# A change to a kernel

A Trainium2 kernel in Tile. Each change is traced through the code before it is run; then its result is given, and at the end why.

## The inputs

From the reference program:

~~~python
D_MODEL = 1024
BATCH = 1
SEQ = 2048
DEPTH = 2
DEC_BATCH = 1
DEC_SEQ = 64
PAST_LEN = 1024
CHUNK = 64
Q_BLOCK = 128
ROPE_THETA = 500000.0
RMS_EPS = 1e-6
NEG_INF = -1e30
N_AB_LAYERS = (DEPTH + 1) // 2
N_C_LAYERS = DEPTH // 2
A_HEADS = 8
A_NOPE = 64
A_ROPE = 32
A_QK = A_NOPE + A_ROPE
A_V = 64
A_Q_RANK = 384
A_KV_RANK = 256
A_WIDTH = A_HEADS * A_V
A_SCALE = A_QK ** -0.5
B_HEADS = 8
B_HEAD_DIM = 64
B_WIDTH = B_HEADS * B_HEAD_DIM
B_PAST_CHUNKS = 8
B_BAND = B_PAST_CHUNKS * CHUNK
B_MAX_REL = 128
B_SCALE = B_HEAD_DIM ** -0.5
C_HEADS = 16
C_KV_HEADS = 2
C_GROUP = C_HEADS // C_KV_HEADS
C_HEAD_DIM = 64
C_WIDTH = C_HEADS * C_HEAD_DIM
C_WINDOW = 128
C_PAST_CHUNKS = C_WINDOW // CHUNK
C_ROT = C_HEAD_DIM // 4
C_SCALE = C_HEAD_DIM ** -0.5
AB_SIZES = (A_Q_RANK, A_KV_RANK, A_ROPE, A_WIDTH, B_WIDTH, B_WIDTH, B_WIDTH, B_WIDTH)
AB_IN = A_Q_RANK + A_KV_RANK + A_ROPE + A_WIDTH + 4 * B_WIDTH
C_IN = 2 * C_WIDTH + 2 * C_KV_HEADS * C_HEAD_DIM
~~~

The reference program's inputs, by name, type and shape:

~~~text
x_prompt: float32 [1, 2048, 1024]
x_sample: float32 [1, 64, 1024]
cache_a_ckv: float32 [1, 1, 1024, 256]
cache_a_krope: float32 [1, 1, 1024, 32]
cache_b_k: float32 [1, 1, 512, 8, 64]
cache_b_v: float32 [1, 1, 512, 8, 64]
cache_c_k: float32 [1, 1, 128, 2, 64]
cache_c_v: float32 [1, 1, 128, 2, 64]
ab_pre_norm: float32 [1, 1024]
ab_post_norm: float32 [1, 1024]
ab_w_in: float32 [1, 1024, 3232]
ab_q_norm: float32 [1, 384]
ab_kv_norm: float32 [1, 256]
ab_w_uq: float32 [1, 384, 768]
ab_w_ukv: float32 [1, 256, 1024]
ab_rel_bias: float32 [1, 8, 257]
ab_w_out: float32 [1, 1024, 1024]
c_pre_norm: float32 [1, 1024]
c_post_norm: float32 [1, 1024]
c_w_in: float32 [1, 1024, 2304]
c_sinks: float32 [1, 16]
c_w_out: float32 [1, 1024, 1024]
~~~

## The kernel

This version passes the check below. Parts that the changes do not touch are left out, as marked.

~~~python
from contextlib import ExitStack
import concourse.bass as bass
import concourse.tile as tile
from concourse import mybir
from concourse._compat import with_exitstack
F32 = mybir.dt.float32
F32R = mybir.dt.float32r
I32 = mybir.dt.int32
AF = mybir.ActivationFunctionType
ALU = mybir.AluOpType
AX = mybir.AxisListType
PSUM = bass.MemoryType.PSUM
DRAM = bass.MemoryType.DRAM
SEQ, DS, PAST, DM = 2048, 64, 1024, 1024
T = SEQ + DS
TK = T + PAST
# ... lines 17 to 30 left out
def tok_tiles(c0, n):
    r = []
    o = 0
    while o < n:
# ... lines 35 to 39 left out
    nb = -(-w // most)
# ... lines 41 to 51 left out
def kernel_body(ctx, tc, a, o, upto=5):
    nc = tc.nc
    S = K()
    dma = nc.sync.dma_start
    def f(x):
        return x.bitcast(F32)
# ... lines 58 to 60 left out
    sG = scratch("sG", [1024, T])
    sQA = [scratch(f"sQA{i}", [512, T]) for i in range(2)]
    sQR = [scratch(f"sQR{i}", [8, 32, T]) for i in range(2)]
    sKA = [scratch(f"sKA{i}", [512, TK]) for i in range(2)]
    sKR = scratch("sKR", [128, TK])
    sVA = scratch("sVA", [8, SEQ, 128])
    sVS = scratch("sVS", [PAST + DS, 512])
    sQB = [scratch(f"sQB{i}", [512, SEQ]) for i in range(2)]
    sKB = [scratch(f"sKB{i}", [512, SEQ]) for i in range(2)]
    sVB = scratch("sVB", [8, SEQ, 128])
    sM = scratch("sM", [512, T])
    sMB = scratch("sMB", [512, T])
    sH = scratch("sH", [T, 1024])
    sKC = scratch("sKC", [128, 2, 2, T])
    sVC = scratch("sVC", [17 * 128, 256])
    sQC = [scratch(f"sQC{i}", [16, 64, T]) for i in range(2)]
    sGC = scratch("sGC", [1024, T])
# ... lines 78 to 80 left out
    qbs = const.tile([128, 4, DS], F32, name="qbs")
    kbs = const.tile([128, 4, DS], F32, name="kbs")
    vbs = const.tile([DS, 512], F32, name="vbs")
    small = ctx.enter_context(tc.tile_pool(name="small", bufs=4))
    def pools(st, side):
        def pool(name, bufs, space=None):
            if space is not None:
                return st.enter_context(tc.tile_pool(name=name, bufs=bufs, space=space, reuse_waits="tile"))
            return st.enter_context(tc.tile_pool(name=name, bufs=bufs, side=side, reuse_waits="tile"))
# ... lines 90 to 138 left out
        for t0, off, r in tok_tiles(c0, n):
# ... lines 140 to 154 left out
    def phase1():
        with ExitStack() as st:
# ... lines 157 to 166 left out
            def x_chunk(c0, n):
                return norm_chunk(px, xin, pt, lambda t0, r: a["x_prompt"][t0:t0 + r] if t0 < SEQ else a["x_sample"],
# ... lines 169 to 208 left out
            def ckv(W, X, c0, n, cT, base):
                krs = ev.tile([128, 512], F32R, name="ev")
                for t0, off, r in tok_tiles(c0, n):
# ... lines 212 to 231 left out
                    dst_c, dst_k = (o[2], o[3]) if t0 < SEQ else (o[8], o[9])
                    q0 = t0 if t0 < SEQ else 0
# ... lines 234 to 240 left out
            def cached(W):
                for half in range(2):
# ... lines 243 to 255 left out
                    dma(sKR[:, T + half * 512:T + half * 512 + 512], f(krs))
                    ukv(W, cT, 0, T + half * 512, 512)
                    for i in range(4):
                        ukv_v(W, cT, i * 128, None, 128, DS + half * 512 + i * 128)
# ... lines 260 to 304 left out
            def vb(W, X, c0, n, h0):
                for t0, off, r in tok_tiles(c0, n):
                    p = pm.tile([128, 512], F32, name="pm")
                    mm3(p[:r, :256], lambda x, k: X[:, x, k, off:off + r], lambda y, k: W[:, y, k, :], KT)
                    if t0 < SEQ:
# ... lines 310 to 312 left out
                    if SEQ - 512 <= t0 < SEQ:
                        e = ev.tile([128, 256], F32, name="ev")
                        copy(e, p[:, :256])
                        dma(o[5][t0 - SEQ + 512:t0 - SEQ + 640, h0 * 64:h0 * 64 + 256], e)
            def rows_out(p, w, row0, dst, c0):
                pass
            def fs(W, X, jj, c0, n, kind, j):
# ... lines 320 to 327 left out
                m = min(n, SEQ - c0)
# ... lines 329 to 332 left out
                if kind == "k" and c0 + n > SEQ - 512:
                    s0 = max(c0, SEQ - 512)
                    e = ev.tile([128, 512], F32, name="ev")
                    copy(e[:, :n - (s0 - c0)], p[:, s0 - c0:n])
                    for t0, off, r in tok_tiles(s0, c0 + n - s0):
# ... lines 338 to 341 left out
                        if t0 < SEQ:
                            dst = o[4][t0 - SEQ + 512:t0 - SEQ + 512 + r]
# ... lines 344 to 360 left out
            for hf in range(2):
# ... lines 362 to 370 left out
                for t0, off, r in tok_tiles(hb, HLEN[hf]):
                    ukv_v(W, cT, off, t0, r, 0 if t0 >= SEQ else None)
# ... lines 373 to 391 left out
    def phase2():
        with ExitStack() as st:
            pool = pools(st, "right")
            one, hd, qp = pool("one2", 1), pool("hd", 2), pool("qp2", 3)
            pp, ppt, ot, sc = pool("pp", 6), pool("ppt", 6), pool("ot", 2), pool("sc", 3)
            ps_s, ps_t, ps_o = pool("ps_s", 4, space=PSUM), pool("ps_t", 3, space=PSUM), pool("ps_o", 1, space=PSUM)
            KR = one.tile([128, TK], F32R, name="KR")
            mask = one.tile([128, 576], F32, name="mask")
            nc.gpsimd.memset(mask, 0.0)
            nc.gpsimd.memset(mask[0:64, 512:576], NEG)
            def load_head(h):
                H = K()
# ... lines 404 to 415 left out
                H.VS = hd.tile([128, 9, 64], F32, name="VS")
                dma(H.VS[:, 0:8], sVS[0:1024, r0:r0 + 64].rearrange("(b p) x -> p b x", p=128))
                dma(H.VS[:64, 8], sVS[1024:1088, r0:r0 + 64])
                return H
            def load_q(H, q0, n):
                Q = qp.tile([128, 3, 256], F32R, name="Q")
                r0 = H.h * 64
                for half in range(2):
                    for s in range(2):
                        dma(f(Q[half * 64:half * 64 + 64, s, :n]), sQA[half ^ s][r0:r0 + 64, q0:q0 + n])
                for qd in range(4):
                    dma(f(Q[qd * 32:qd * 32 + 32, 2, :n]), sQR[qd % 2][H.h, :, q0:q0 + n])
                return Q
            class Unit:
                def __init__(self, h, i):
# ... lines 431 to 434 left out
                    if self.sample:
                        self.r, self.k0, self.w = DS, SEQ, DS + PAST
                        self.Q, self.qo = load_q(self.H, SEQ, DS), 0
                        self.rsum = rs[:DS, 16, h % 2:h % 2 + 1]
                    else:
                        if i % 2 == 0:
                            self.H.Q = load_q(self.H, i * 128, 256)
                        self.r, self.k0, self.w = 128, 0, (i + 1) * 128
                        self.Q, self.qo = self.H.Q, (i % 2) * 128
# ... lines 444 to 448 left out
                def score(self, j):
# ... lines 450 to 452 left out
                    for x in range(3):
                        rhs = (self.H.KA if x < 2 else KR)[:, self.k0 + o0:self.k0 + o0 + n]
                        nc.tensor.matmul(s[:r, :n], self.Q[:, x, self.qo:self.qo + r], rhs, start=(x == 0), stop=(x == 2))
# ... lines 456 to 463 left out
                def exp(self, j):
                    if j == 0:
                        self.P = pp.tile([128, 2048], F32, name="P")
                        self.se = sc.tile([128, 4], F32, name="se", bufs=6) if self.nb > 1 else None
                    o0, n = self.parts[j]
                    r = self.r
                    acc = self.rsum if self.nb == 1 else self.se[:r, j:j + 1]
                    nc.scalar.activation(self.P[:r, o0:o0 + n], self.s.pop(j)[:r, :n], AF.Exp, bias=self.m[:r, 6:7],
                                         accum_out=acc)
# ... lines 473 to 479 left out
                def turn(self, b0):
                    i, e = self.i, self.i % 2
                    if e == 0:
                        self.H.PT[b0] = ppt.tile([128, 2, 4, 256], F32R, name="PT")
                    elif b0 not in self.H.PT:
                        self.H.PT[b0] = ppt.tile([128, 2, 4, 256], F32R, name="PT")
                        nc.gpsimd.memset(f(self.H.PT[b0][:, :, 0, 0:128]), 0.0)
                    PT = self.H.PT[b0]
# ... lines 488 to 493 left out
                    def low():
# ... lines 495 to 499 left out
                    if e == 1:
                        self.H.PT.pop(b0)
                    return low
            avq, late, extra = [], [], []
            accs = {}
            def av(task):
                h, i, b0, cnt, PT = task
                H = heads[h]
                if b0 == 0 and i % 4 == 1:
                    accs[h] = ps_o.tile([128, 2, 256], F32, name="acc")
                acc = accs[h]
                for b in range(cnt):
                    for x in range(2):
                        nc.tensor.matmul(acc[:, (i // 2) % 2], H.V[:, b0 + b], PT[:, x, b], start=(b0 + b == 0 and x == 0),
                                         stop=(b0 + b == i and x == 1))
                if b0 + cnt == i + 1 and i % 4 == 3:
                    OT = state[h // 2][0]
                    orow = slice((h % 2) * 64, (h % 2) * 64 + 64)
                    def evac():
                        tbm = sc.tile([64, 512], F32, name="tbm", bufs=2)
                        copy(tbm, acc[64:128].rearrange("p a q -> p (a q)"))
                        nc.vector.tensor_tensor(OT[orow, (i - 3) * 128:(i + 1) * 128],
                                                acc[0:64].rearrange("p a q -> p (a q)"), tbm, op=ALU.add)
                    late.append(evac)
            def sample_av(H, P):
                PT = ppt.tile([128, 9, DS], F32, name="PT")
                for b0, nb in ((0, 8), (8, 1)):
                    t = ps_t.tile([128, 8, DS], F32, name="t")
                    kk = 128 if nb == 8 else 64
                    for b in range(nb):
                        nc.tensor.transpose(t[:kk, b], P[:DS, (b0 + b) * 128:(b0 + b) * 128 + kk], ident[:DS, :DS])
                    copy(PT[:kk, b0:b0 + nb], t[:kk, :nb])
                acc = ps_o.tile([128, 2, 256], F32, name="acc")
                for b in range(9):
                    kk = 128 if b < 8 else 64
                    nc.tensor.matmul(acc[:64, 0, :DS], H.VS[:kk, b], PT[:kk, b], start=(b == 0), stop=(b == 8))
                return acc
            def finish(hp, OT, rs):
                ri = sc.tile([128, 17, 2], F32, name="ri", bufs=2)
                def piece(b0):
# ... lines 540 to 542 left out
                    c0, c1 = b0 * 128, min(T, (b0 + nb) * 128)
                    G = ot.tile([128, 512], F32, name="G")
                    dma(G[:, :c1 - c0], sG[hp * 128:hp * 128 + 128, c0:c1])
# ... lines 546 to 552 left out
                    nc.gpsimd.tensor_tensor(OT[:, c0:c1], OT[:, c0:c1], G[:, :c1 - c0], op=ALU.mult)
# ... lines 554 to 560 left out
            def open_step(st_):
                h, blocks = st_
                if blocks[0] == 0:
                    if h == 0:
                        heads[0] = load_head(0)
                    if h % 2 == 0:
                        state[h // 2] = (ot.tile([128, T], F32, name="OT"), sc.tile([128, 17, 2], F32, name="rsum", bufs=2))
# ... lines 568 to 570 left out
                return [Unit(h, i) for i in blocks]
            cur = open_step(steps[0])
            with tc.manual_schedule(engines={mybir.EngineType.PE, mybir.EngineType.DVE, mybir.EngineType.Activation}):
                for u in cur:
                    for j in range(u.nb):
                        u.score(j)
                for n in range(len(steps)):
                    nxt = open_step(steps[n + 1]) if n + 1 < len(steps) else []
                    for u in cur:
                        for j in range(u.nb):
                            u.exp(j)
                        u.sums()
                    pend, late = late, []
                    S_ = [(u, j) for u in nxt for j in range(u.nb)]
                    T_ = [(u, b0) for u in cur for b0 in u.groups()]
# ... lines 586 to 588 left out
                    while js < ns or jt < nt:
                        if js < ns and (jt >= nt or js - LEAD < (jt * ns) / max(nt, 1)):
                            S_[js][0].score(S_[js][1])
                            js += 1
                            if lows:
                                lows.pop(0)()
# ... lines 595 to 598 left out
                        else:
                            if len(lows) >= 3:
                                lows.pop(0)()
# ... lines 602 to 605 left out
                    if extra:
                        extra.pop(0)()
                    if cur[0].sample:
                        while avq:
                            av(avq.pop(0))
                        for fn in late:
                            fn()
                        late = []
                        h = cur[0].h
                        a_s = sample_av(cur[0].H, cur[0].P)
                        OT = state[h // 2][0]
                        late.append(lambda h=h, OT=OT, a_s=a_s: copy(OT[(h % 2) * 64:(h % 2) * 64 + 64, SEQ:T], a_s[:64, 0, :DS]))
                        if h % 2 == 1:
                            extra += finish(h // 2, *state[h // 2])
                    else:
                        keep = 0 if cur[0].i % 2 == 0 and len(cur) == 1 else AV_KEEP
                        while len(avq) > keep:
                            av(avq.pop(0))
                    cur = nxt
                for fn in late + extra:
                    fn()
    def load_wout(J, W, wk, src):
        sv = src.rearrange("(k p) c -> p k c", p=128)
        for k in range(KT):
            R = wk.tile([128, DM], F32, name="z", bufs=2)
            dma(R, sv[:, k])
            yield
            copy(W[:, 0, k], R)
            nc.gpsimd.tensor_tensor(W[:, 1, k], R, W[:, 0, k], op=ALU.subtract)
            if k % 2:
                yield
        J.loaded = True
    def out_proj(bank, wk, M, W, r, res, g_post):
# ... lines 639 to 641 left out
        for c in range(2):
            cs = slice(c * 512, c * 512 + 512)
            p = bank()
            for k in range(KT):
                for t, (x, y) in enumerate(TERMS):
                    nc.tensor.matmul(p[:r], M[:, x, k, :r], W[:, y, k, cs], start=(k == 0 and t == 0),
                                     stop=(k == KT - 1 and t == 2))
                yield 1
            copy(z[:r, cs], p[:r])
            nc.scalar.activation(sq[:r], z[:r, cs], AF.Square, accum_out=ss[:r, c:c + 1])
        def tail():
            nc.gpsimd.tensor_tensor(ss[:r, 0:1], ss[:r, 0:1], ss[:r, 1:2], op=ALU.add)
            y = rstd_of(ss[:r, 0:1], r, DM, nc.gpsimd)
            yield
            yield
            for c in range(2):
                cs = slice(c * 512, c * 512 + 512)
                nc.vector.scalar_tensor_tensor(z[:r, cs], z[:r, cs], y, g_post[:r, cs], op0=ALU.mult, op1=ALU.mult)
                yield
            nc.gpsimd.tensor_tensor(res[:r], z[:r], res[:r], op=ALU.add)
            yield
        return tail()
    def projections(J, wk, W, g_post, put):
        while True:
            if not J.ready or not J.loaded:
                yield 0
                continue
            MM, x, t0, r = J.ready.pop(0)
            tail = yield from out_proj(J.bank, wk, MM, W, r, x, g_post)
            def store(tail=tail, t0=t0, r=r, x=x):
                yield from tail
                put(t0, r, x)
            J.tails.add(store())
            J.done += 1
    def jobs(banks):
        J = K()
        J.loaded, J.ready, J.made, J.done, J.banks, J.n, J.credit = False, [], 0, 0, banks, 0, 0.0
        J.side, J.tails, J.load, J.samp = Fill(), Fill(), Fill(), Fill()
        def bank():
            p, n = J.banks[J.n % len(J.banks)]
            J.n += 1
            return p.tile([128, 512], F32, name=n)
        def pump(rate):
            J.credit += rate
            while J.credit > 0:
                next(J.proj)
                J.credit -= 1
        def rest():
            J.load.pump(1)
            (J.side if J.side.q else J.samp).pump(1)
            J.tails.pump(1)
        J.bank, J.pump, J.rest = bank, pump, rest
        return J
    class Fill:
        def __init__(self):
            self.q = []
        def add(self, g):
            self.q.append(g)
        def pump(self, n):
            while n > 0 and self.q:
                try:
                    next(self.q[0])
                    n -= 1
                except StopIteration:
                    self.q.pop(0)
        def drain(self):
            self.pump(10 ** 9)
    ORDERED = {mybir.EngineType.PE, mybir.EngineType.DVE, mybir.EngineType.Activation}
    def phase3():
        with ExitStack() as st:
            pool = pools(st, "left")
            hd, one, ppt, pp = pool("hd3", 2), pool("one3", 1), pool("ppt3", 1), pool("pp3", 3)
            ot, sc, wo = pool("ot3", 2), pool("sc3", 3), pool("wo3", 1)
            ld, wk = pool("ld3", 1), pool("wk3", 1)
            ps_s, ps_t = pool("ps_s3", 2, space=PSUM), pool("ps_t3", 2, space=PSUM)
            ps_o, ps_p = pool("ps_o3", 1, space=PSUM), pool("ps_p3", 1, space=PSUM)
            J = jobs([(ps_p, "proj")])
            bias = one.tile([128, 8, 640], F32, name="bias")
            def build_bias():
                E = scratch("sE", [8, 768])
                e8 = pp.tile([128, 640], F32, name="P")
# ... lines 723 to 729 left out
                for h in range(8):
                    b = pp.tile([128, 640], F32, name="P")
# ... lines 732 to 740 left out
            for i in range(NPT):
                PT = ppt.tile([128, 2, 6, 256], F32R, name=f"PT{i}")
# ... lines 743 to 746 left out
            def load_head(quad, h):
                H = K()
# ... lines 749 to 752 left out
                H.Q = hd.tile([128, 2, 512], F32R, name="Q")
                H.K = hd.tile([128, 1024], F32R, name="K")
                H.V = hd.tile([128, 8, 128], F32R, name="V")
                for half in range(2):
                    for s in range(2):
                        dma(f(H.Q[half * 64:half * 64 + 64, s]), sQB[half ^ s][r0:r0 + 64, q0:q0 + 512])
# ... lines 759 to 761 left out
            class Unit:
# ... lines 763 to 778 left out
                def score(self):
# ... lines 780 to 785 left out
                    for c in range(nb):
                        for x in range(2):
                            nc.tensor.matmul(s[:, c, :n], H.Q[:, x, q:q + 128], H.K[:, k0 + c * n:k0 + c * n + n],
# ... lines 789 to 793 left out
                def exp(self):
                    nb, n = self.nb, self.n
                    self.P = pp.tile([128, 640], F32, name="P")
                    nc.scalar.activation(self.P[:, :self.w].rearrange("p (c n) -> p c n", c=nb), self.s[:, :nb, :n], AF.Exp,
                                         bias=self.m[:, 1:2], accum_out=self.rsum)
# ... lines 799 to 801 left out
                def turn(self, g):
# ... lines 803 to 807 left out
                    PT = self.PT = self.H.PT
# ... lines 809 to 815 left out
                def av(self, half):
                    nblk, off = self.nblk, self.off
                    if half == 0 and self.j == 1:
                        accs[self.quad, self.h] = ps_o.tile([128, 2, 256], F32, name="acc")
                    acc = accs[self.quad, self.h][:, self.j // 2]
                    for b in range(half * (nblk // 2), nblk // 2 if half == 0 else nblk):
                        for x in range(2):
                            nc.tensor.matmul(acc, self.H.V[:, self.base - self.H.b0 + b], self.PT[:, x, off + b],
                                             start=(b == 0 and x == 0), stop=(b == nblk - 1 and x == 1))
                def out(self):
                    OT, rs = OTs[self.quad, self.h // 2]
                    acc = accs.pop((self.quad, self.h))
                    h = self.h
                    tbm = sc.tile([64, 512], F32, name="tbm", bufs=2)
                    copy(tbm, acc[64:128].rearrange("p a q -> p (a q)"))
                    nc.vector.tensor_tensor(OT[(h % 2) * 64:(h % 2) * 64 + 64], acc[0:64].rearrange("p a q -> p (a q)"), tbm,
                                            op=ALU.add)
                    if h % 2 == 1:
                        J.side.add(finish(h // 2, OT, rs, self.quad * 512, 512, [self.quad * 4 + d for d in range(4)], h == 7))
            def finish(hp, OT, rs, t0, n, blocks, last=False):
# ... lines 836 to 838 left out
                G = ot.tile([128, 512], F32, name="G")
                dma(G[:, :n], sG[512 + hp * 128:640 + hp * 128, t0:t0 + n])
                rb = sc.tile([128, 4, 2, 64], F32, name="rb", bufs=1)
                nc.gpsimd.tensor_copy(rb[:, :nb], ri[:, :nb, :, None].to_broadcast([128, nb, 2, 64]))
                yield
                yield
# ... lines 845 to 848 left out
                nc.gpsimd.tensor_tensor(OT[:, :n], OT[:, :n], G[:, :n], op=ALU.mult)
                dma(sMB[hp * 128:hp * 128 + 128, t0:t0 + n], OT[:, :n])
                if last:
                    for d in range(0, n, 128):
                        J.load.add(token_tile(t0 + d, min(128, n - d)))
            def token_tile(t0, r):
# ... lines 855 to 858 left out
                dma(x[:r], a["x_prompt"][t0:t0 + r] if t0 < SEQ else a["x_sample"])
                yield
                yield
                while J.made - J.done >= 2:
                    yield
# ... lines 864 to 867 left out
                yield
                yield
                J.ready.append((MM, x, t0, r))
            def sample():
                rs = sc.tile([128, 1, 2], F32, name="rss", bufs=2)
                nc.gpsimd.memset(rs, 1.0)
                for hp in range(4):
                    KS = hd.tile([128, 576], F32, name="KS", bufs=1)
# ... lines 876 to 878 left out
                    VS = kc[:, 1].rearrange("p (b c) -> p b c", b=4)
                    dma(VS, a["cache_b_v"][:, hp * 128:hp * 128 + 128].rearrange("(b p) c -> p b c", p=128))
                    yield
# ... lines 882 to 884 left out
                    copy(KS[:, 0:512], t.rearrange("p b c -> p (b c)"))
                    nc.gpsimd.tensor_copy(KS[:, 512:576], kbs[:, hp])
                    OT = ot.tile([128, DS], F32, name="OTs", bufs=1)
                    for hh in range(2):
                        h = 2 * hp + hh
                        hr = slice(hh * 64, hh * 64 + 64)
                        yield
                        s = ps_s.tile([128, 2, 512], F32, name="s")
                        for c in range(2):
                            nc.tensor.matmul(s[:64, c, :288], qbs[hr, hp], KS[hr, c * 288:c * 288 + 288], start=True, stop=True)
# ... lines 895 to 899 left out
                        P = pp.tile([128, 640], F32, name="P")
                        nc.scalar.activation(P[:64, :576].rearrange("p (c n) -> p c n", c=2), s[:64, :, :288], AF.Exp,
                                             bias=m[:64, 1:2], accum_out=rs[:64, 0, hh:hh + 1])
                        yield
# ... lines 904 to 907 left out
                        PT = sc.tile([128, 5, 64], F32, name="PTs", bufs=1)
                        copy(PT[:, 0:4], t[:, 0:4])
                        copy(PT[:64, 4], t[:64, 4])
                        yield
                        acc = ps_t.tile([128, 512], F32, name="t")
                        for b in range(5):
                            V = VS[:, b, hr] if b < 4 else vbs[:, h * 64:h * 64 + 64]
                            nc.tensor.matmul(acc[:64, :64], V, PT[:128 if b < 4 else 64, b], start=(b == 0), stop=(b == 4))
                        copy(OT[hr, :64], acc[:64, :64])
                    yield
                    J.side.add(finish(hp, OT, rs, SEQ, DS, [0], hp == 3))
            units = [(quad, h, j) for quad in range(4) for h in range(8) for j in range(4)]
            heads, OTs, accs = {}, {}, {}
            cur = Unit(*units[0])
# ... lines 922 to 924 left out
            with tc.manual_schedule(engines=ORDERED):
                build_bias()
                cur.score()
                cur.exp()
                J.samp.add(sample())
                J.load.add(load_wout(J, W, wk, a["ab_w_out"]))
                avs, late = [], None
                for n, u in enumerate(units):
                    nxt = Unit(*units[n + 1]) if n + 1 < len(units) else None
                    if nxt:
                        nxt.score()
                    lows, gs = [], cur.groups()
                    if late:
                        late()
                        late = None
                    for q in range(2):
                        J.pump(RATE3 / 3)
                        if q < len(gs):
                            lows.append(cur.turn(gs[q]))
                    if avs:
                        v, half = avs.pop(0)
                        v.av(half)
                        if half and v.j == 3:
                            late = v.out
                    J.pump(RATE3 / 3)
                    for fn in lows:
                        fn()
                    if nxt:
                        nxt.exp()
                    if cur.j % 2 == 1:
                        avs += [(cur, 0), (cur, 1)]
                    J.rest()
                    cur = nxt
                for v, half in avs:
                    v.av(half)
                v.out()
                J.banks += [(ps_t, "t"), (ps_o, "acc")]
                while J.done < 17:
                    J.rest()
                    J.pump(4)
                J.side.drain()
                J.tails.drain()
    def phase4():
        with ExitStack() as st:
# ... lines 969 to 986 left out
            def kv(W, X, c0, n):
                for t0, off, r in tok_tiles(c0, n):
# ... lines 989 to 1009 left out
                    dma(sVC[t0:t0 + r], f(v2[:r]).rearrange("p g a d -> p (g a d)"))
                    k2 = ev.tile([128, 2, 2, 128], F32R, name="k2", bufs=2)
                    k_stack(kt, r, k2, 0)
                    dma(sKC[:, :, :, t0:t0 + r], f(k2[:, :, :, :r]))
                    if t0 >= SEQ - 128:
                        vo = ev.tile([128, 128], F32, name="vo", bufs=2)
                        copy(vo[:r], p[:r, 128:256])
                        for dk, src in ((0, kt[:r, :, 0]), (1, vo[:r])):
                            dst = o[6 + dk] if t0 < SEQ else o[12 + dk][64:128]
# ... lines 1019 to 1021 left out
            def cached():
# ... lines 1023 to 1025 left out
                k_stack(kt, 128, S.KCS, 0)
# ... lines 1027 to 1029 left out
                copy(S.VCS[:, :, 0], pv)
                nc.vector.tensor_tensor(S.VCS[:, :, 1], pv, S.VCS[:, :, 0], op=ALU.subtract)
# ... lines 1032 to 1039 left out
            for hf in range(2):
                for col, specs in pieces:
                    w = 256 if specs == ["kv"] else 128 * len(specs)
                    W = load_w(pw, raw, w_in[:, col:col + w], KT, w, SLOT)
                    for ci, (c0, n) in enumerate(HALVES[hf]):
# ... lines 1045 to 1051 left out
                        for jj, j in enumerate(specs):
# ... lines 1053 to 1055 left out
                            if j >= 8:
                                e = ev.tile([128, 512], F32, name="ev")
                                nc.scalar.activation(e[:, :n], p[:, :n], AF.Silu)
                                dma(sGC[(j - 8) * 128:(j - 7) * 128, c0:c0 + n], e[:, :n])
                            elif j >= 2:
# ... lines 1061 to 1064 left out
                                for x, q in ((0, hi), (1, lo)):
                                    dma(sQC[x][:, 8 * j:8 * j + 8, c0:c0 + n], f(q[:, :n]))
                            elif j == 1:
                                cs = tb.tile([128, 2, 384], F32, name="cs")
                                dma(cs[:, :, :n], a["crope"][:, :, c0:c0 + n])
                                x1, x2 = ps[0], ps[1]
                                t = [ev.tile([128, 512], F32, name="ev") for _ in range(4)]
                                nc.vector.tensor_mul(t[0][:, :n], x1[:, :n], cs[:, 0, :n])
                                nc.vector.tensor_mul(t[1][:, :n], x2[:, :n], cs[:, 1, :n])
                                nc.vector.tensor_mul(t[2][:, :n], x2[:, :n], cs[:, 0, :n])
                                nc.vector.tensor_mul(t[3][:, :n], x1[:, :n], cs[:, 1, :n])
                                for i, op in ((0, ALU.subtract), (1, ALU.add)):
                                    u, v = t[2 * i], t[2 * i + 1]
                                    nc.gpsimd.tensor_tensor(u[:, :n], u[:, :n], v[:, :n], op=op)
                                    hi = ev.tile([128, 512], F32R, name="ev")
                                    copy(hi[:, :n], u[:, :n])
                                    lo = ev.tile([128, 512], F32R, name="ev")
                                    nc.gpsimd.tensor_tensor(lo[:, :n], u[:, :n], hi[:, :n], op=ALU.subtract)
                                    for x, q in ((0, hi), (1, lo)):
                                        dma(sQC[x][:, 8 * i:8 * i + 8, c0:c0 + n], f(q[:, :n]))
                        if specs[-1] == 15 and hf == 0:
                            build(HALVES[1][ci])
    def phase5():
        with ExitStack() as st:
            pool = pools(st, "left")
            qp, one, pp, ppt = pool("qp5", 2), pool("one5", 1), pool("pp5", 3), pool("ppt5", 4)
            ot, sc, wo, wk = pool("ot5", 2), pool("sc5", 3), pool("wo5", 1), pool("wk5", 1)
            ps_s, ps_t = pool("ps_s5", 2, space=PSUM), pool("ps_t5", 2, space=PSUM)
            ps_o, ps_p = pool("ps_o5", 1, space=PSUM), pool("ps_p5", 1, space=PSUM)
            J = jobs([(ps_p, "proj")])
            J.open = 0
            mask = one.tile([128, 256], F32, name="mask")
            nc.gpsimd.memset(mask, 0.0)
            nc.gpsimd.memset(mask[0:64, 192:256], NEG)
            nc.gpsimd.memset(mask[64:128, 0:64], NEG)
            zero = one.tile([128, 1], F32, name="zero")
            nc.gpsimd.memset(zero, 0.0)
            sink = row_bcast(one, a["c_sinks"], 16, "sink")
            nsink = one.tile([128, 16], F32, name="nsink")
            nc.vector.tensor_scalar(nsink, sink, -1.0, None, op0=ALU.mult)
            ssink = one.tile([128, 8], F32, name="ssink")
            nssink = one.tile([128, 8], F32, name="nssink")
            for e in range(2):
                nc.vector.tensor_copy(ssink[e * 64:e * 64 + 64], sink[e * 64:e * 64 + 64].rearrange("p (j e) -> p j e", e=2)[:, :, e])
            nc.vector.tensor_scalar(nssink, ssink, -1.0, None, op0=ALU.mult)
            class Soft:
                def score(self, lhs, widths, mk, w, snk, nsnk, rsum):
                    self.w, self.snk, self.rsum = w, snk, rsum
                    s = self.s = ps_s.tile([128, 4, 256], F32, name="s")
                    m = self.m = sc.tile([128, 3, 4], F32, name="m", bufs=4)
                    for c in range(4):
# ... lines 1116 to 1124 left out
                def exp(self, cs):
                    m, w = self.m, self.w
                    if cs[0] == 0:
                        self.P = pp.tile([128, 4, 256], F32, name="P")
                    for c in cs:
                        nc.scalar.activation(self.P[:, c, :w], self.s[:, c, :w], AF.Exp, bias=m[:, 1, c:c + 1],
                                             accum_out=m[:, 0, c:c + 1])
                    if cs[-1] == 3:
                        nc.scalar.activation(m[:, 2], m[:, 2], AF.Exp)
                        nc.gpsimd.tensor_tensor(self.rsum, m[:, 0], m[:, 2], op=ALU.add)
                def turn(self, k0, kk):
# ... lines 1136 to 1138 left out
                    PT = ppt.tile([128, 2, 512], F32R, name="PT")
                    copy(PT[:kk, 0], t[:kk])
                    return PT, lambda: lo_of(PT[:kk, 1], t[:kk], PT[:kk, 0])
            def values(acc, PT, V, kk, first, last):
                for x in range(2):
                    nc.tensor.matmul(acc, V, PT[:kk, x], start=(first and x == 0), stop=(last and x == 1))
            def gate(OT, ri, G, t0, r):
# ... lines 1146 to 1156 left out
                yield
                for g in range(2):
                    t = ps_t.tile([128, 512], F32, name="t")
                    tv = t.rearrange("p (j q) -> p j q", j=4)
                    js = slice(g * 4, g * 4 + 4)
                    for j in range(4):
                        nc.tensor.transpose(tv[:, j], rbs[g][:, j].rearrange("p e d -> p (e d)"), ident)
                    if r == 128:
                        nc.vector.tensor_tensor(OT[:, js], OT[:, js], tv, op=ALU.mult)
                    else:
                        for e in range(2):
                            er = slice(e * 64, e * 64 + 64)
                            nc.vector.tensor_tensor(OT[er, js, :r], OT[er, js, :r], tv[er, :, er], op=ALU.mult)
                    yield
                nc.gpsimd.tensor_tensor(OT[:, :, :r], OT[:, :, :r], G[:, :, :r], op=ALU.mult)
                while J.made - J.done >= 2:
                    yield
                J.made += 1
                MM = ot.tile([128, 2, KT, 128], F32R, name="MM", bufs=2)
                yield
                copy(MM[:, 0, :, :r], OT[:, :, :r])
                nc.gpsimd.tensor_tensor(MM[:, 1, :, :r], OT[:, :, :r], MM[:, 0, :, :r], op=ALU.subtract)
# ... lines 1179 to 1192 stand in the diff
                    self.lo = max(0, i - 1)
                    self.nb = i - self.lo + 1
# ... lines 1195 to 1201 stand in the diff
                    while J.open >= 2:
                        J.rest()
                        J.pump(1)
                    J.open += 1
                    self.OT = ot.tile([128, 8, 128], F32, name="OT", bufs=2)
                    self.rs = sc.tile([128, 2, 2, 4], F32, name="rsum", bufs=2)
            class Unit(Soft):
                def __init__(self, i, g, e):
                    if (g, e) == (0, 0):
                        blocks[i] = Block(i)
                    self.B, self.g, self.e = blocks[i], g, e
                    self.tasks = []
                def start(self):
                    B, g, e, w = self.B, self.g, self.e, self.B.w
                    hs = slice(g * 8 + e, g * 8 + 8, 2)
                    self.score(lambda c: B.Q[:, g * 8 + 2 * c + e], [(w, [B.KC[:, g, x, :w] for x in range(2)])],
                               mask[:, 256 - w:256], w, sink[:, hs], nsink[:, hs], B.rs[:, g, e])
                def av(self):
                    acc = self.acc = ps_o.tile([128, 512], F32, name="acc")
                    for b, PT in enumerate(self.tasks):
                        values(acc, PT, self.B.VC[:, b, self.g], 128, b == 0, b == self.B.nb - 1)
                def out(self):
                    B, g, e = self.B, self.g, self.e
                    tbm = sc.tile([64, 512], F32, name="tbm", bufs=2)
                    copy(tbm, self.acc[64:128])
                    nc.vector.tensor_tensor(B.OT[e * 64:e * 64 + 64, g * 4:g * 4 + 4].rearrange("p j q -> p (j q)"),
                                            self.acc[0:64], tbm, op=ALU.add)
                    if (g, e) == (1, 1):
                        ri = sc.tile([128, 2, 2, 4], F32, name="ri", bufs=2)
# ... lines 1231 to 1249 stand in the diff
                    PT0, low = u.turn(0, 128)
                    low()
                    PT1, low = u.turn(128, 64)
                    low()
# ... lines 1254 to 1260 stand in the diff
                    tv = tbm.rearrange("p (j e q) -> p j e q", e=2, q=64)
                    for e in range(2):
                        nc.vector.tensor_tensor(OT[e * 64:e * 64 + 64, g * 4:g * 4 + 4], av[:, :, e], tv[:, :, e], op=ALU.add)
                    yield
                ri = sc.tile([128, 2, 4], F32, name="ris", bufs=1)
                nc.vector.reciprocal(ri, rs)
                J.side.add(gate(OT, ri, G, SEQ, DS))
            units = [(i, g, e) for i in range(16) for g in range(2) for e in range(2)]
            blocks = {}
            cur = Unit(*units[0])
            W = wo.tile([128, 2, KT, DM], F32R, name="Wo")
# ... lines 1272 to 1304 stand in the diff
                    J.pump(4)
                J.side.drain()
                J.tails.drain()
    phase1()
    if upto >= 2:
        phase2()
    if upto >= 3:
        phase3()
    if upto >= 4:
        keep = ctx.enter_context(tc.tile_pool(name="keep", bufs=1, side="right", reuse_waits="tile"))
        S.KCS = keep.tile([128, 2, 2, 128], F32R, name="KCS")
        S.VCS = keep.tile([128, 2, 2, 64], F32R, name="VCS")
        phase4()
    if upto >= 5:
        phase5()
    elif upto == 3:
        dma(o[0], sH[0:SEQ])
        dma(o[1], sH[SEQ:T])
_INS = ['x_prompt', 'x_sample', 'cache_a_ckv', 'cache_a_krope', 'cache_b_k', 'cache_b_v', 'cache_c_k', 'cache_c_v',
        'ab_pre_norm', 'ab_post_norm', 'ab_w_in', 'ab_q_norm', 'ab_kv_norm', 'w_uq', 'w_ukv', 'rel', 'ab_w_out',
        'c_pre_norm', 'c_post_norm', 'c_w_in', 'c_sinks', 'c_w_out', 'ident', 'anti', 'krope', 'qrope', 'crope', 'ckrope']
_OUT_SHAPES = [(1, 2048, 1024), (1, 64, 1024), (1, 1, 2048, 256), (1, 1, 2048, 32), (1, 1, 512, 8, 64),
# ... lines 1327 to 1330 left out
def _rope_tables(np):
    pos = np.concatenate([np.arange(SEQ), PAST + np.arange(DS)]).astype(np.float32)
# ... lines 1333 to 1338 left out
    pad = np.zeros((2, 17 * 128 - T, 16), np.float32)
    kr = np.concatenate([ca, pad], 1).reshape(2, 17, 128, 16).transpose(2, 1, 0, 3)
    pad = np.zeros((2, 17 * 128 - T, 8), np.float32)
# ... lines 1342 to 1345 left out
def arrange(np, inputs):
    x = {k: np.asarray(v) for k, v in inputs.items()}
    a = {}
    a["x_prompt"] = x["x_prompt"].reshape(SEQ, DM)
    a["x_sample"] = x["x_sample"].reshape(DS, DM)
# ... lines 1351 to 1393 left out
~~~

## The check

Each version is built for the chip and then run in the instruction-level simulator with its race detector on. The run must end, and the outputs must be finite and agree with the reference within bounds. A version can fail by a data race, a semaphore race, a deadlock, NaN or inf, wrong values, a read of memory that it has not written, or a refusal by the build. The simulator fills memory that was never written with NaN and refuses most reads of bytes that still belong to an earlier tile. Tile gives a tile its slot at its first write; tiles of one tag take their slots in the order in which the code first writes them, while other ready work may be reordered; a deadlock over slots is found when the kernel is built. The race detector takes semaphore waits and drains, with what follows from them, as order. Queue order serves between TensorE's matmuls and transposes, except in the row-tile case below; on another engine it does not order a compute instruction's write after an earlier compute instruction's read, whatever the distance. It also counts as data races, when nothing orders them, two engines on one PSUM bank and 32-partition quadrant, reads included; two matmuls from different row tiles of one tiling mode into one bank and quadrant; and two Pool instructions in which different Q7 cores both read or both write the same 16 partitions, the cores being counted from each operand's start partition. A wait on an engine's compute instruction covers its earlier compute instructions. Most reads of SBUF or PSUM bytes last written under another tensor's name are refused, padding included.

## Change 1, to the kernel above

~~~diff
--- before.py
+++ after.py
@@ -1179,14 +1179,6 @@
                 J.open -= r == 128
                 yield
                 J.ready.append((MM, x, t0, r))
-            def load(t0, r):
-                Q = qp.tile([128, 16, 128], F32R, name="Q")
-                Qv = Q.rearrange("p h t -> p (h t)")[:, :16 * r].rearrange("p (h t) -> p h t", h=16)
-                for x in range(2):
-                    dma(f(Qv[x * 64:x * 64 + 64]), sQC[x][:, :, t0:t0 + r].rearrange("h d t -> d h t"))
-                G = qp.tile([128, 8, 128], F32, name="G", bufs=2)
-                dma(G[:, :, :r], sGC[:, t0:t0 + r].rearrange("(j p) t -> p j t", p=128))
-                return Q, G
             class Block:
                 def __init__(self, i):
                     self.i = i
@@ -1195,7 +1187,12 @@
                     self.w = self.nb * 128
                     self.KC = qp.tile([128, 2, 2, 256], F32R, name="KC")
                     dma(f(self.KC[:, :, :, :self.w]), sKC[:, :, :, self.lo * 128:i * 128 + 128])
-                    self.Q, self.G = load(i * 128, 128)
+                    t0 = i * 128
+                    self.Q = qp.tile([128, 16, 128], F32R, name="Q")
+                    for x in range(2):
+                        dma(f(self.Q[x * 64:x * 64 + 64]), sQC[x][:, :, t0:t0 + 128].rearrange("h d t -> d h t"))
+                    self.G = qp.tile([128, 8, 128], F32, name="G")
+                    dma(self.G, sGC[:, t0:t0 + 128].rearrange("(j p) t -> p j t", p=128))
                     self.VC = qp.tile([128, 2, 2, 128], F32R, name="VC")
                     dma(f(self.VC[:, :self.nb]).rearrange("p b g x -> p b (g x)"),
                         sVC[self.lo * 128:i * 128 + 128].rearrange("(b p) x -> p b x", p=128))
@@ -1231,19 +1228,22 @@
                         nc.vector.reciprocal(ri, B.rs)
                         J.side.add(gate(B.OT, ri, B.G, B.i * 128, 128))
             def sample():
-                Q, G = load(SEQ, DS)
-                KC = qp.tile([128, 2, 2, 256], F32R, name="KC")
-                dma(f(KC[:, :, :, :DS]), sKC[:, :, :, SEQ:T])
-                VC = qp.tile([128, 2, 2, 128], F32R, name="VC")
-                dma(f(VC[:DS, 0]).rearrange("p g x -> p (g x)"), sVC[SEQ:T])
-                QS = Q.rearrange("p h t -> p (h t)")[:, :16 * DS].rearrange("p (h t) -> p h t", h=16)
+                QS = qp.tile([128, 16, DS], F32R, name="QS", bufs=1)
+                for x in range(2):
+                    dma(f(QS[x * 64:x * 64 + 64]), sQC[x][:, :, SEQ:T].rearrange("h d t -> d h t"))
+                G = qp.tile([128, 8, DS], F32, name="GS", bufs=1)
+                dma(G, sGC[:, SEQ:T].rearrange("(j p) t -> p j t", p=128))
+                KC = qp.tile([128, 2, 2, DS], F32R, name="KS", bufs=1)
+                dma(f(KC), sKC[:, :, :, SEQ:T])
+                VC = qp.tile([128, 2, 128], F32R, name="VS", bufs=1)
+                dma(f(VC[:DS]).rearrange("p g x -> p (g x)"), sVC[SEQ:T])
                 OT = ot.tile([128, 8, DS], F32, name="OTs", bufs=1)
                 rs = sc.tile([128, 2, 4], F32, name="rss", bufs=1)
                 yield
                 for g in range(2):
                     u = Soft()
                     u.score(lambda c: QS[:, g * 8 + 2 * c:g * 8 + 2 * c + 2].rearrange("p h q -> p (h q)"),
-                            [(128, [S.KCS[:, g, x] for x in range(2)]), (64, [KC[:, g, x, :DS] for x in range(2)])],
+                            [(128, [S.KCS[:, g, x] for x in range(2)]), (64, [KC[:, g, x] for x in range(2)])],
                             zero.to_broadcast([128, 192]), 192, ssink[:, g * 4:g * 4 + 4], nssink[:, g * 4:g * 4 + 4], rs[:, g])
                     u.exp([0, 1, 2, 3])
                     yield
@@ -1254,7 +1254,7 @@
                     yield
                     acc = ps_t.tile([128, 512], F32, name="t")
                     values(acc, PT0, S.VCS[:, g].rearrange("p a d -> p (a d)"), 128, True, False)
-                    values(acc, PT1, VC[:64, 0, g], 64, False, True)
+                    values(acc, PT1, VC[:64, g], 64, False, True)
                     tbm = sc.tile([64, 512], F32, name="tbm", bufs=2)
                     copy(tbm, acc[64:128])
                     av = acc[0:64].rearrange("p (j e q) -> p j e q", e=2, q=64)
@@ -1272,33 +1272,36 @@
             g_post = row_bcast(wo, a["c_post_norm"], DM, "g_post")
             J.proj = projections(J, wk, W, g_post, lambda t0, r, x: dma(o[0][t0:t0 + r] if t0 < SEQ else o[1], x[:r]))
             with tc.manual_schedule(engines=ORDERED):
-                cur.start()
-                cur.exp([0, 1, 2, 3])
+                us = {0: cur, 1: Unit(*units[1])}
+                us[0].start()
+                us[0].exp([0, 1, 2, 3])
+                us[1].start()
                 J.load.add(load_wout(J, W, wk, a["c_w_out"]))
                 J.load.add(sample())
                 late = None
-                for n in range(len(units)):
-                    nxt = Unit(*units[n + 1]) if n + 1 < len(units) else None
+                for n in range(len(units) + 1):
+                    cur, prv, nxt = us.get(n), us.get(n - 1), us.get(n + 1)
                     if nxt:
-                        nxt.start()
-                    if late:
-                        late()
+                        nxt.exp([0, 1, 2, 3])
+                    if n + 2 < len(units):
+                        us[n + 2] = Unit(*units[n + 2])
+                        us[n + 2].start()
                     for b in range(2):
-                        if b < cur.B.nb:
+                        low = None
+                        if cur and b < cur.B.nb:
                             PT, low = cur.turn(b * 128, 128)
                             cur.tasks.append(PT)
                         J.pump(RATE5 / 2)
-                        if b < cur.B.nb:
+                        if low:
                             low()
-                        if nxt:
-                            nxt.exp([0, 1] if b == 0 else [2, 3])
-                    cur.av()
-                    late = cur.out
+                        if b == 0 and prv:
+                            prv.av()
+                    if prv:
+                        prv.out()
+                        us.pop(n - 1)
                     if not J.loaded:
                         J.load.pump(1)
                     J.rest()
-                    cur = nxt
-                late()
                 J.banks += [(ps_t, "t"), (ps_o, "acc")]
                 while J.done < 17:
                     J.rest()
~~~

### Trace

1. The diff, in order.
- `load` goes. `Block` loads `Q` [128,16,128] and `G` [128,8,128] itself, tags `Q` and `G`, pool default of 2.
- `sample` gets its own tags `QS`, `GS`, `KS`, `VS`, one buffer each, instead of slots of `Q`, `G`, `KC`, `VC`.
- Its score reads `KC[:, g, x]`, its values read `VC[:64, g]`.
- The main loop becomes a three-deep pipeline over `us`: exp of n+1, start of n+2, turn of n, av and out of n-1, with one extra trip.

2. Block loads. `Q` is 16*128*4 = 8 KiB, written in two halves of 64 partitions, all columns. `G` is written whole. `f(...)` bitcasts to F32, so the DMA on `nc.sync` does not cast. Every byte that `B.Q[:, g*8+2*c+e]` reads has a writer under that name.

3. Sample loads. `QS` has 64 columns per head and both halves written; the lambda takes two adjacent heads, a 128-wide stationary operand. `KS` is written over its whole [2,2,64]. `VS` is [128,2,128] with partitions 0 to 63 written; the reader is `VC[:64, g]`, the same 64. `GS` is [128,8,64], full, and `gate(OT, ri, G, SEQ, DS)` reads `G[:, :, :r]` with r = 64. The old `Qv` packing gave the same layout, so no unwritten byte is read.

4. Space. The new names cost 4 + 2 + 1 + 1 = 8 KiB per partition. `W` is 64 KiB, the `qp` pairs 36, `ppt5` 16, `pp5` 12 and `MM` 16; the sizes of `x`, `rbs`, `z` and others are left out, so the total against about 208 KiB cannot be formed. A refusal remains an unverified possibility.

5. Loop by hand. Before it: start(0), exp(0), start(1). n = 0: exp(1), start(2), turn(0,0); block 0 has nb = 1, so b = 1 is skipped; no `prv`. n = 1: exp(2), start(3), turn(1), av(0) at b = 0, out(0). n = 30: exp(31), start(32), turns of 30, av(29), out(29). n = 63: no `nxt`, turn(63), av(62). n = 64: `cur` is None, `low` stays None, av(63), out(63). Each unit gets every stage once.

6. Does `ps_s`, with two slots of two banks, suffice? start(n+2) writes the slot of unit n, whose exp stands one trip earlier. Sample's score comes in `J.load.pump`, when n+1 is already exponentiated, and its exp is in the same step; after a pump at the end of a trip the next start follows exp(n+2). Every release is earlier in the ordered streams, so the slots turn over. Banks: 4 + 2 + 1 + 1 = 8, unchanged.

7. `P`, three slots: n and n+1 live, plus sample's across one yield. While sample's is held, P(n+3) takes the slot of P(n+1), turned on trip n+1 before that exp on trip n+2. `m` has four slots for at most two live units and sample. Both close.

8. Block slots. Block i is made at n = 4i-2. Block i-2's last unit is 4i-5: its start read `Q` and `KC` at n = 4i-7, its av read `VC` at n = 4i-4, and its out created the gate there. `while J.open >= 2` runs `J.rest()` and `J.pump(1)` until that gate passes `J.open -= r == 128`, after its visible `G` and `OT` reads. At i = 2, n = 6, `J.made - J.done` is 0, so the gate is not held back. Later `J.pump(1)` moves projections, `W` being loaded. The Python loop ends, and the two-slot tags are free in order. The diff separates sample from `Q` and `KC`.

9. `acc` in `ps_o`, one slot: av(n-1) at b = 0 of trip n follows out(n-2) at the end of trip n-1. `out` reads `self.acc` before the next av. A wait on the read covers PSUM bank sharing.

10. `PT` in `ppt5`, four slots. Ordinary trip: unit n-1 holds two, turn(n,0) is the third, av(n-1) releases two, turn(n,1) follows. Sample adds two, held across the yield before `values`. `load_wout` makes 12 yields at two pumps a trip, so sample starts about n = 6. If sample's turns fall between trips n-1 and n, then PT(n-1) x 2 + sample x 2 = 4, and turn(n,0) wants a fifth. Is that a cycle?

11. The copy into that fifth tile waits for av(n-1), which stands later. On PE the order is transposes of turn(n,0), projections of `J.pump(RATE5 / 2)`, av(n-1). The transposes need `ps_t`, freed by earlier lows. av(n-1) needs `acc`, freed by out(n-2), and PTs already written. PE thus reaches av(n-1) without the blocked copy, unless the pump crosses a change of `proj` bank: then `bank()` waits for `copy(z[:r, cs], p[:r])`, behind the blocked copy if both use one engine. That would be a cycle.

12. How often is that crossing? It is one in eight yields of `out_proj`, and only on the trips just after sample's two g turns. The projections can begin only once block 0's gate has appended to `J.ready`, about the end of n = 6 or later, so the first crossing is at the ninth projection step. If sample's turns fall at n = 6 to 9, a pump of two or three steps may well miss it. `RATE5` and the copy engine are in lines left out, so the coincidence is not shown.

13. Queue order. Act, DVE and PE follow code order, while semaphores between writes and reads come from Tile's tracking of the accesses to each tile; DMA loads have their own waits. The Trainium skill's PSUM page names bank by quadrant as the unit of collision; all `s`, `t`, `acc` and `proj` tiles hold separate banks, so no new pairing arises.

14. Weighing. Indices, shapes and writers hold; slots turn over by code order. The riskiest new access is the fifth `PT` tile beside sample: PE passes to av(n-1) through matmuls that do not need it, save on a bank change in the pump. A deadlock is the main doubt and space the second; a pass is the likelier forecast.

Verdict before the run: it passes the check (chance of passing: 62 in 100).

### Result

The version deadlocked.

~~~text
DeadlockException: Deadlock detected!
Tile x_27144 (needed by I-27145, InstDMACopy from kernel.py::1147) is waiting for a slot of tag 'x' (without tag= or offset=, a tile's tag is its name) of pool 'wk5' (bufs=2); all of that tag's slots are held by x_26606, x_26977.
Tile G_27072 (needed by I-27073, InstDMACopy from kernel.py::1195) is waiting for a slot of tag 'G' (without tag= or offset=, a tile's tag is its name) of pool 'qp5' (bufs=2); all of that tag's slots are held by G_26470, G_26683.
Tile VC_27390 (needed by I-27391, InstDMACopy from kernel.py::1197) is waiting for a slot of tag 'VC' (without tag= or offset=, a tile's tag is its name) of pool 'qp5' (bufs=2); all of that tag's slots are held by VC_26685, VC_27074.
Tile proj_27015 (needed by I-27016, InstMatmult from kernel.py::647) is waiting for a slot of tag 'proj' (without tag= or offset=, a tile's tag is its name) of pool 'ps_p5' (bufs=1); all of that tag's slots are held by proj_26839.
Tile KC_27744 (needed by I-27745, InstDMACopy from kernel.py::1189) is waiting for a slot of tag 'KC' (without tag= or offset=, a tile's tag is its name) of pool 'qp5' (bufs=2); all of that tag's slots are held by KC_27067, KC_27383.
Tile Q_27746 (needed by I-27747, InstDMACopy from kernel.py::1193) is waiting for a slot of tag 'Q' (without tag= or offset=, a tile's tag is its name) of pool 'qp5' (bufs=2); all of that tag's slots are held by Q_27069, Q_27385.
Tile PT_27011 (needed by I-27012, InstActivation from kernel.py::114) is waiting for a slot of tag 'PT' (without tag= or offset=, a tile's tag is its name) of pool 'ppt5' (bufs=4); all of that tag's slots are held by PT_26928, PT_26947, PT_26966, PT_26974.
If the tiles on a line above must be live at the same time, raise bufs= for their tag or give some of them another tag.
  line 1394, in kernel: nc, feed = build(arrange(np, inputs))
  line 1388, in build: with tile.TileContext(nc, schedule_with_timeline_sim=TLS) as tc:
~~~

## Trying a fix

Steps 10 and 11 found this cycle. PT_27011 is the fifth tile, needed by I-27012, an InstActivation; by the numbering, PT_26966 and PT_26974 are likely sample's. proj_27015, held up by proj_26839, is the bank change. Sample must release its pair before the next turn.

~~~diff
--- before.py
+++ after.py
@@ -1252,5 +1252,4 @@
                     PT1, low = u.turn(128, 64)
                     low()
-                    yield
                     acc = ps_t.tile([128, 512], F32, name="t")
                     values(acc, PT0, S.VCS[:, g].rearrange("p a d -> p (a d)"), 128, True, False)
~~~

Without that yield, sample's values follow its turns before the next trip, so turn(n,0) needs no slot freed by av(n-1). An ordinary trip then holds at most four PT tiles, and sample's own pair waits only for matmuls already queued. No space is added. The x, G, VC, KC and Q waits look like consequences. The SBUF total and an earlier sample gate remain doubts, but a pass is likelier. Chance of passing: 83 in 100.

The patched version passed the check.

The pass bears out the cycle of steps 10 and 11 for the build and the check; the patched version was not run on a chip. It does not show which tiles were sample's. The patch cures the fault. It gives up a `yield` older than the change, and so any work placed between sample's turns and `values`. The pipeline stays. A fifth slot for `ppt5` would also break the cycle, untried.

## Why change 1 failed

The rule comes from the message and the code: a slot is freed only when its tile's readers are done, and `manual_schedule(engines=ORDERED)` keeps PE and Activation in code order. Before the change `cur.av()` ran within its own trip, so at the next `turn` only the sample's pair was still live, and two slots were free for that unit.

On a chip. The build stops while the instructions are being ordered, so no program exists and nothing reaches a chip.

The trace in hindsight. Step 12 went wrong. Steps 10 and 11 had the cycle, yet step 12 set it aside as a coincidence that a pump "may well miss".

The printed code showed more than that. A bank change falls on every eighth step of `out_proj`. `sample` held its pair across a `yield` for both values of `g`, so there were up to two chances; a pair whose `yield` falls inside the `while J.open >= 2` loop, before its last round, is read before the next turn. Nothing printed ties the pump's phase to the sample's, so no printed line excludes the meeting, and the slot cycle should have led the forecast. The doubt about engines was also smaller than stated: the `PT` copy and the `z` copy call the same `copy`, though its body is left out and the message names Activation for the `PT` copy alone.

Step 6's "the slots turn over" is argued for `ps_s` only and is right there; step 14 repeats it for all tags against step 10. The space doubt of step 4 did not come true: the patched version has the same new tiles and builds.

To carry over. When a pipeline is deepened so that a consumer moves a trip later, count the live tiles of each tag together with any generator that holds tiles across a `yield`. If the count exceeds the slots, treat any call between the blocked write and the freeing reader, such as a pump that may change PSUM banks, as able to close a cycle unless a line excludes it.
